# A change to a kernel

A Trainium2 kernel in Tile for eight cores. Each change is traced through the code before it is run; then its result is given, and at the end why.

## The inputs

From the reference program:

~~~python
D_MODEL = 1024
BATCH = 1
SEQ = 256
DEPTH = 2
DEC_BATCH = 1
DEC_SEQ = 256
PAST_LEN = 128
D_FF = 2816
CONF_WIDTH = D_MODEL
CONF_KERNEL = 31
SSD_EXPAND = 2
SSD_INNER = SSD_EXPAND * D_MODEL
SSD_HEAD_DIM = 64
SSD_HEADS = SSD_INNER // SSD_HEAD_DIM
SSD_GROUPS = 8
SSD_STATE = 128
SSD_CONV = 5
SSD_CHUNK = 128
SSD_CONV_DIM = SSD_INNER + 2 * SSD_GROUPS * SSD_STATE
N_IN = 2 * CONF_WIDTH + SSD_INNER + SSD_CONV_DIM + 2 * SSD_HEADS + 2 * D_MODEL
EPS = 1e-6
kernel_name = "hybrid_conformer_ssd_gated_encoder"
~~~

The reference program's inputs, by name, type and shape, before any split over the cores:

~~~text
x_prompt: bfloat16 [1, 256, 1024]
x_sample: bfloat16 [1, 256, 1024]
ffn1_norm: bfloat16 [2, 1024]
ffn1_w_up: bfloat16 [2, 1024, 5632]
ffn1_w_down: bfloat16 [2, 2816, 1024]
mix_norm: bfloat16 [2, 1024]
w_in: bfloat16 [2, 1024, 10304]
gate_bias: bfloat16 [2, 2048]
conf_dw_w: bfloat16 [2, 31, 1024]
conf_dw_b: bfloat16 [2, 1024]
conf_ln_g: bfloat16 [2, 1024]
conf_ln_b: bfloat16 [2, 1024]
conf_w_out: bfloat16 [2, 1024, 1024]
ssd_conv_w: bfloat16 [2, 5, 4096]
ssd_conv_b: bfloat16 [2, 4096]
ssd_dt_bias: bfloat16 [2, 2, 32]
ssd_A_log: bfloat16 [2, 2, 32]
ssd_D: bfloat16 [2, 32]
ssd_norm: bfloat16 [2, 2048]
ssd_w_out: bfloat16 [2, 2048, 1024]
w_o: bfloat16 [2, 1024, 1024]
ffn2_norm: bfloat16 [2, 1024]
ffn2_w_up: bfloat16 [2, 1024, 5632]
ffn2_w_down: bfloat16 [2, 2816, 1024]
final_norm: bfloat16 [1024]
~~~

## The kernel

This version passes the check below. Parts that the changes do not touch are left out, as marked.

~~~python
from concourse import mybir
import concourse.bass as bass
BF = mybir.dt.bfloat16
F32 = mybir.dt.float32
AF = mybir.ActivationFunctionType
ALU = mybir.AluOpType
AX = mybir.AxisListType
C8 = ("core_a", "core_b", "hbm")
GROUPS = [list(range(8))]
EPS = 1e-6
NL = 2
N = 256
Q = 128
FS = 352
TP = (128, 128, 96)
ROWS = {}
_n = 0
for _name, _cnt in (("dw", 31), ("dwb", 1), ("lng", 1), ("lnb", 1), ("n1", 1), ("n2", 1),
                    ("ga", 1), ("gb", 1), ("cw", 20), ("cb", 4), ("sn", 2), ("D", 2), ("fn", 1)):
    ROWS[_name] = _n
    _n += _cnt
NROWS = _n
# ... lines 23 to 40 left out
class Kern:
    def __init__(self, tc, ins, outs, const, wpool, big, work, ps, dram=None):
        self.tc, self.nc, self.ins, self.outs = tc, tc.nc, ins, outs
        self.const, self.wpool, self.big, self.work, self.ps = const, wpool, big, work, ps
    def setup_consts(self):
        nc, const = self.nc, self.const
        self.pid = nc.sync.partition_id()
        g = nc.gpsimd
        def tri(name, op, cm, st, fill_else=0.0):
            t = const.tile([128, 128], BF, name=name)
            g.memset(t[:], 1.0)
            g.affine_select(out=t[:], in_=t[:], pattern=[[st, 128]], compare_op=op, fill=0.0, base=0,
                            channel_multiplier=cm)
            return t
        self.ident = const.tile([128, 128], BF, name="ident")
# ... lines 56 to 62 left out
        self.ones = const.tile([128, 128], BF, name="ones")
        nc.vector.memset(self.ones[:], 1.0)
        self.mhalf = const.tile([128, 8], F32, name="mhalf")
        nc.vector.memset(self.mhalf[:], -0.5)
    def load_x(self, s):
        nc, const = self.nc, self.const
        x = self.ins["x_prompt" if s == 0 else "x_sample"]
        if s == 0:
            xt = self.wpool.tile([128, 2, 1024], BF, name="xt0", tag="sw", bufs=1)
        else:
            xt = self.wpool.tile([128, 2, 1024], BF, name="xt1", tag="d31", bufs=2)
        nc.sync.dma_start(out=xt[:], in_=x[0].rearrange("(c p) d -> p c d", p=128))
        return xt
    def load_xs(self, s):
        x = self.ins["x_prompt" if s == 0 else "x_sample"]
        xs = self.const.tile([128, 2, 128], BF, name=f"xs{s}")
        self.nc.sync.dma_start(out=xs[:], in_=x[0].rearrange("(c p) d -> p c d", p=128)[:, :, bass.ds(self.pid * 128, 128)])
        return xs
    def load_g8(self):
        g8 = self.const.tile([8, 128], BF, name="g8")
        self.nc.sync.dma_start(out=g8[:], in_=self.ins["ffn1_norm"][0].rearrange("(k p) -> k p", k=8))
        self.g8 = g8
        self.nm0 = self.const.tile([128, NL], BF, name="nm0")
        self.nm = self.const.tile([128, NL], F32, name="nm")
        self.nc.sync.dma_start(out=self.nm0[:], in_=self.ins["mix_norm"][:].rearrange("l c -> c l"))
    def vec_thunks(self):
        nc, const, ins, pid = self.nc, self.const, self.ins, self.pid
        v = const.tile([128, NL, 128], BF, name="vecs")
        dtb = const.tile([128, NL, 8], BF, name="dtb")
        al = const.tile([128, NL, 8], BF, name="al")
        self.dtb, self.vec_raw, self.al = dtb, v, al
        R = ROWS
        def row(r, n=1):
            return v[r:r + n, :, :]
        out = []
        def add(dst, src):
            out.append((0.1, lambda: [nc.sync.dma_start(out=dst, in_=src)]))
# ... lines 100 to 119 left out
    def prep_g8(self):
        nc = self.nc
        pt = self.ps.tile([128, 8], BF, name="g8ps", tag="ms")
        nc.tensor.transpose(pt[:], self.g8[:], self.ident[0:8, 0:8])
        self.g8T = self.const.tile([128, 8], F32, name="g8T")
        nc.vector.tensor_copy(self.g8T[:], pt[:])
        nc.vector.tensor_copy(self.nm[:], self.nm0[:])
    def prep_vecs(self):
        nc, const = self.nc, self.const
        self.vec = []
        for l in range(NL):
            pt = self.ps.tile([128, NROWS + 1], BF, name=f"vps{l}", tag="ms")
            nc.tensor.transpose(pt[:, 0:NROWS], self.vec_raw[0:NROWS, l, :], self.ident[0:NROWS, 0:NROWS])
            t = const.tile([128, NROWS], F32, name=f"vecT{l}")
            nc.vector.tensor_copy(t[:], pt[:, 0:NROWS])
            h = const.tile([128, 2], F32, name=f"hgb{l}")
            nc.vector.tensor_scalar(h[:], t[:, ROWS["ga"]:ROWS["ga"] + 2], 0.5, None, op0=ALU.mult)
            self.vec.append((t, h))
        ea = const.tile([128, NL, 8], F32, name="ea")
        nc.scalar.activation(ea[:], self.al[:], AF.Exp)
        self.A = const.tile([128, NL, 8], F32, name="A")
        nc.vector.tensor_scalar(self.A[:], ea[:], -1.0, None, op0=ALU.mult)
    def diag_thunks(self, l):
        nc = self.nc
        t, _ = self.vec[l]
        d31 = self.wpool.tile([128, 31, 128], BF, name=f"d31_{l}", tag="d31", bufs=2)
        d5 = self.wpool.tile([128, 20, 128], BF, name=f"d5_{l}", tag="d5", bufs=2)
# ... lines 147 to 156 left out
    def ffn_thunks(self, l, f):
        nc, ins, pid = self.nc, self.ins, self.pid
        up = self.wpool.tile([128, 8, 2 * FS], BF, name=f"up{l}{f}", tag="up", bufs=2)
        dn = self.wpool.tile([128, 8, 3, 128], BF, name=f"dn{l}{f}", tag="dn", bufs=2)
# ... lines 161 to 175 left out
    def win_thunks(self, l):
        pid = self.pid
        w = self.wpool.tile([128, 8, 776], BF, name=f"win{l}", tag="win", bufs=1)
        return self.col_thunks(l, "win", w, ((0.45, 768, 4, pid * 4 + 8192), (0.45, 772, 4, pid * 4 + 8224),
                                             (1.56, 0, 256, pid * 256 + 4096), (1.46, 256, 128, pid * 128 + 6144),
                                             (1.46, 384, 128, pid * 128 + 7168), (1.46, 640, 128, pid * 128 + 1024),
                                             (1.46, 512, 128, pid * 128)))
    def wing_thunks(self, l):
        pid = self.pid
        w = self.wpool.tile([128, 8, 512], BF, name=f"wing{l}", tag="wing", bufs=1)
        return self.col_thunks(l, "wing", w, ((1.56, 0, 256, pid * 256 + 2048), (1.46, 256, 128, pid * 128 + 8256),
                                              (1.46, 384, 128, pid * 128 + 9280)))
    def col_thunks(self, l, key, w, cols):
        nc = self.nc
        self.win[(key, l)] = w
        src = self.ins["w_in"][l].rearrange("(k p) c -> p k c", p=128)
        out = []
        for cost, c0, n, off in cols:
            for k in range(0, 8, 4):
                out.append((cost / 2, lambda k=k, c0=c0, n=n, off=off: [nc.sync.dma_start(
                    out=w[:, k:k + 4, c0:c0 + n], in_=src[:, k:k + 4, bass.ds(off, n)])]))
        return out
    def out_thunks(self, l):
        nc, ins = self.nc, self.ins
        cw = self.wpool.tile([128, 8, 128], BF, name=f"cw{l}", tag="cw", bufs=1)
        sw = self.wpool.tile([128, 16, 128], BF, name=f"sw{l}", tag="sw", bufs=1)
        wo = self.wpool.tile([128, 8, 128], BF, name=f"wo{l}", tag="wo", bufs=1)
        self.wout[l] = (cw, sw, wo)
        out = [(1.46, lambda: [nc.sync.dma_start(out=cw[:], in_=ins["conf_w_out"][l].rearrange("(k p) c -> p k c", p=128))])]
        for h in range(2):
            out.append((1.46, lambda h=h: [nc.sync.dma_start(
                out=sw[:, 8 * h:8 * h + 8, :],
                in_=ins["ssd_w_out"][l].rearrange("(k p) c -> p k c", p=128)[:, 8 * h:8 * h + 8, :])]))
        out.append((1.46, lambda: [nc.sync.dma_start(out=wo[:], in_=ins["w_o"][l].rearrange("(k p) c -> p k c", p=128))]))
        return out
    def gather(self, dst, src):
        cc = self.cc
        sem = cc.sems[self.nsem]
        self.nsem += 1
        inc = cc.remote_dma_broadcast_einops(dst, src, remote_sem=sem, repeat="R p f -> S p R f")
        cc.wait_inc(sem, inc, acquire=[dst])
    def alloc_stream(self, s):
        big = self.big
        st = {}
        st["xall"] = big.tile([128, 8, N], BF, name=f"xall{s}")
        st["ssall"] = big.tile([128, 8, 2], F32, name=f"ssall{s}")
        hb = big.tile([128, 24 * N], BF, name=f"hb{s}")
        st["hb"] = hb
        st["hall"] = [hb[:, t * 8 * N:(t + 1) * 8 * N].rearrange("p (r n) -> p r n", r=8) for t in range(3)]
        st["vall"] = st["hall"][2]
        st["mall"] = big.tile([128, 8, N], BF, name=f"mall{s}")
        st["sall"] = big.tile([128, 8, 4], F32, name=f"sall{s}")
        st["res"] = big.tile([128, N], F32, name=f"res{s}")
        st["xp"] = big.tile([128, 4, N + 4], BF, name=f"xp{s}")
        st["vp"] = big.tile([128, N + 30], BF, name=f"vp{s}")
        nc = self.nc
        nc.gpsimd.memset(st["xp"][:], 0.0)
        nc.gpsimd.memset(st["vp"][:], 0.0)
        return st
    def first_x(self, s, xt):
        nc, st = self.nc, self.st[s]
        xn = self.work.tile([128, 8, N], BF, name="xn", tag=f"xn{s}")
        pts = []
        for c in range(2):
            pt = self.ps.tile([128, 8, 128], BF, name="xtp", tag="mm")
            for k in range(8):
                nc.tensor.transpose(pt[:, k, :], xt[:, c, k * 128:(k + 1) * 128], self.ident[:])
            pts.append(pt)
        for k in (0, 4):
            for c in range(2):
                nc.vector.tensor_tensor(xn[:, k:k + 4, c * 128:(c + 1) * 128], pts[c][:, k:k + 4, :],
                                        self.g8T[:, k:k + 4].unsqueeze(2).to_broadcast([128, 4, 128]), op=ALU.mult)
        st["xn"] = xn
    def first_r(self, s, xt):
        nc, st = self.nc, self.st[s]
        ss = self.work.tile([128, 2], F32, name="ss0", tag="ss0", bufs=2)
        junk = self.work.tile([128, 1024], BF, name="junk", tag="junk", bufs=2)
        for c in range(2):
            nc.scalar.activation(junk[:], xt[:, c, :], AF.Square, accum_out=ss[:, c:c + 1])
        st["r"] = self.rsqrt(ss[:], 1.0 / 1024, 2)
    def first_res(self, s, xs):
        nc, st = self.nc, self.st[s]
        pr = self.ps.tile([128, 2, 128], BF, name="xsp", tag="ms")
        for c in range(2):
            nc.tensor.transpose(pr[:, c, :], xs[:, c, :], self.ident[:])
        nc.vector.tensor_copy(st["res"][:], pr[:].rearrange("p c f -> p (c f)"))
    def rsqrt(self, ss, scale, n, dtype=F32):
        nc = self.nc
        t = self.work.tile([128, n], F32, name="rt", tag=f"rt{n}", bufs=2)
        nc.vector.tensor_scalar(t[:], ss, scale, EPS, op0=ALU.mult, op1=ALU.add)
        r = self.work.tile([128, n], dtype, name="rr", tag="rr" if dtype == F32 else "rrb", bufs=4)
        nc.gpsimd.tensor_tensor(r[:], t[:], self.mhalf[:, 0:n], op=ALU.pow)
        return r
    def rowbc(self, out, col):
        self.mm(out, col.to_broadcast([128, 128]), self.ident[:], start=True, stop=True)
    def mm(self, *a, **k):
        r = self.nc.tensor.matmul(*a, **k)
        self.last_mm = r
        return r
    def send_x(self, s, gvec, final=False):
        nc, st = self.nc, self.st[s]
        e = self.vt[s]
        sq = self.work.tile([128, N], BF, name="sq", tag="sq", bufs=2)
        nc.scalar.activation(sq[:], st["res"][:], AF.Square)
        pay = self.work.tile([128, N], BF, name="pay", tag=f"pay{s}")
        if final:
            xb = self.work.tile([128, N], BF, name="fxb", tag="sq", bufs=2)
# ... lines 283 to 287 left out
        pss = self.ps.tile([128, 2], F32, name="pss", tag="ms")
        for c in range(2):
            self.mm(pss[:, c:c + 1], sq[:, c * 128:(c + 1) * 128], self.ones[:, 0:1], start=True, stop=True)
        if final:
            pt = self.ps.tile([128, 2, 128], BF, name="fps", tag="ms")
            for c in range(2):
                nc.tensor.transpose(pt[:, c, :], xb[:, c * 128:(c + 1) * 128], self.ident[:])
        pay2 = self.work.tile([128, 2], F32, name="pay2", tag=f"payss{s}")
        nc.vector.tensor_copy(pay2[:], pss[:])
        self.gather(st["ssall"][:], pay2[:])
        if final:
            nc.vector.tensor_copy(pay[:], pt[:].rearrange("p c f -> p (c f)"))
            self.gather(st["xall"][:], pay[:])
        st["xn"] = st["xall"]
        st["xrdy"], st["rrdy"] = (e if not final else self.vt[s]) + 4.5, self.vt[s] + 3.8
        st["r"] = None
    def recv_r(self, s, dtype=F32):
        nc, st = self.nc, self.st[s]
        if st["r"] is None:
            red = self.work.tile([128, 2], F32, name="red", tag="red", bufs=2)
            nc.vector.tensor_reduce(red[:], st["ssall"][:].rearrange("p r c -> p c r"), axis=AX.X, op=ALU.add)
            st["r"] = self.rsqrt(red[:], 1.0 / 1024, 2, dtype)
        return st["r"]
    def make_rbc(self, s, rb):
        pr = self.ps.tile([128, N], F32, name="prx", tag="ms")
        for c in range(2):
            self.rowbc(pr[:, c * 128:(c + 1) * 128], rb[:, c:c + 1])
        rbc = self.work.tile([128, N], F32, name="rbc", tag=f"rbc{s}")
        self.nc.scalar.copy(rbc[:], pr[:])
        return rbc
    def at(self, s, when):
        return max(0.0, when - self.vt[s])
    def ffn(self, s, l, f):
        nc, st = self.nc, self.st[s]
        tt = nc.vector.tensor_tensor
        yield self.at(s, st["xrdy"]), 1.6, 2
        self.need(("f", l, f))
        up, dn = self.wf[(l, f)]
        xn = st["xn"]
        pm3 = self.ps.tile([128, 2, 2, 96], F32, name="pm3", tag="mm")
        w3 = up[:].rearrange("p k (ab f) -> p k ab f", ab=2)[:, :, :, 256:352]
        for c in range(2):
            for k in range(8):
                self.mm(pm3[:, c], xn[:, k, c * 128:(c + 1) * 128], w3[:, k], start=(k == 0), stop=(k == 7))
        yield self.at(s, st["rrdy"]), 0, 0, "silu"
        r = self.recv_r(s)
        rb = self.work.tile([128, 2], BF, name="rb", tag="rb", bufs=2)
        nc.vector.tensor_copy(rb[:], r[:])
        s3 = self.work.tile([128, 2, 96], BF, name="s3", tag="s3", bufs=2)
        h3 = self.work.tile([128, 2, 96], BF, name="h3", tag="h3", bufs=2)
        for c in range(2):
            nc.scalar.activation(s3[:, c, :], pm3[:, c, 0, :], AF.Silu, scale=r[:, c:c + 1])
            nc.vector.scalar_tensor_tensor(h3[:, c, :], pm3[:, c, 1, :], r[:, c:c + 1], s3[:, c, :], op0=ALU.mult, op1=ALU.mult)
        rbr = max(st["rrdy"], self.vt[s]) + 1.0
        e = {}
        rbc = None
        for t in range(2):
            yield (0.0, 2.1, 1 - t, "silu")
            pm = self.ps.tile([128, 2, N], F32, name="pm", tag="mm")
            for ab in range(2):
                cols = up[:, :, ab * FS:ab * FS + 256].rearrange("p k (c t) -> p k t c", t=2)[:, :, t, :]
                for k in range(8):
                    self.mm(pm[:, ab, :], cols[:, k, :], xn[:, k, :], start=(k == 0), stop=(k == 7))
            if t == 0:
                yield self.at(s, rbr), 0.3, 0, "silu"
                rbc = self.make_rbc(s, rb)
                pt = self.ps.tile([128, 2, 128], BF, name="h3t", tag="ms")
                for c in range(2):
                    nc.tensor.transpose(pt[0:96, c, :], h3[:, c, :], self.ident[:])
                h = self.work.tile([128, N], BF, name="h", tag=f"h{s}2")
                nc.vector.tensor_copy(h[0:96, :], pt[0:96].rearrange("p c n -> p (c n)"))
                self.gather(st["hall"][2][0:96, :, :], h[0:96, :])
                e[2] = self.vt[s] - 0.7
            e[t] = self.vt[s]
            sa = self.work.tile([128, N], BF, name="sa", tag="sa", bufs=2)
            tt(sa[:], pm[:, 0, :], rbc[:], op=ALU.mult)
            nc.scalar.activation(sa[:], sa[:], AF.Silu)
            sb = self.work.tile([128, N], BF, name="sb", tag="sb", bufs=2)
            tt(sb[:], pm[:, 1, :], rbc[:], op=ALU.mult)
            h = self.work.tile([128, N], BF, name="h", tag=f"h{s}{t}")
            tt(h[:], sb[:], sa[:], op=ALU.mult)
            self.gather(st["hall"][t][:], h[:])
        e[0] += 0.5
        pd = None
        i = 0
        for t in (2, 0, 1):
            yield self.at(s, e[t] + 4.5), 1.05, 1
            P = TP[t]
            if pd is None:
                pd = self.ps.tile([128, N], F32, name="pd", tag="acc")
            for r in range(8):
                self.mm(pd[:], dn[0:P, r, t, :], st["hall"][t][0:P, r, :], start=(i == 0), stop=(i == 23))
                i += 1
        self.done(("f", l, f), s)
        nc.vector.scalar_tensor_tensor(st["res"][:], pd[:], 0.5, st["res"][:], op0=ALU.mult, op1=ALU.add)
    def proj(self, out, s, l, col, key="win"):
        w, xn = self.win[(key, l)], self.st[s]["xn"]
        for k in range(8):
            self.mm(out, w[:, k, col:col + 128], xn[:, k, :], start=(k == 0), stop=(k == 7))
    def mixer(self, s, l):
        nc, st, work = self.nc, self.st[s], self.work
        tt = nc.vector.tensor_tensor
        yield self.at(s, st["xrdy"]), 2.1, 4
        self.need(("win", l))
        self.need("vec")
        w, xn = self.win[("win", l)], st["xn"]
        vec, hgb = self.vec[l]
        xp = st["xp"]
        xc = work.tile([128, 4, N], BF, name="xc", tag=f"xc{s}")
        def proj2(c0, c1, tag="mm"):
            pm = self.ps.tile([128, 2, N], F32, name="pm", tag=tag)
            self.proj(pm[:, 0, :], s, l, c0)
            self.proj(pm[:, 1, :], s, l, c1)
            return pm
        def evict(out, pm):
            tt(out, pm, rbc[:].unsqueeze(1).to_broadcast([128, 2, N]), op=ALU.mult)
        pm1 = proj2(256, 384)
        if l == 0 and s == 0:
            self.push(("wing", 0), self.wing_thunks(0))
            self.push(("out", 0), self.out_thunks(0))
            self.push(("f", 0, 2), self.ffn_thunks(0, 2))
            self.push(("f", 1, 1), self.ffn_thunks(1, 1))
        yield self.at(s, st["rrdy"]), 0.3, 0
        pdt = self.ps.tile([128, 2, 8], F32, name="pdt", tag="ms")
        for c in range(2):
            for k in range(8):
                self.mm(pdt[:, c, :], xn[:, k, c * 128:(c + 1) * 128], w[:, k, 768:776], start=(k == 0), stop=(k == 7))
        r = self.recv_r(s)
        rb = work.tile([128, 2], BF, name="rb", tag="rb", bufs=2)
        nc.vector.tensor_copy(rb[:], r[:])
        tr = work.tile([128, 2, 8], F32, name="dtr", tag=f"dtr{s}")
        for c in range(2):
            nc.vector.scalar_tensor_tensor(tr[:, c, :], pdt[:, c, :], r[:, c:c + 1], self.dtb[:, l, :], op0=ALU.mult, op1=ALU.add)
        ab = work.tile([128, 2, 8], F32, name="dab", tag=f"dab{s}")
        nc.vector.scalar_tensor_tensor(ab[:], tr[:], -1.0, tr[:], op0=ALU.mult, op1=ALU.min)
        yield self.at(s, st["rrdy"] + 1.6), 0.15, 0
        rbc = self.make_rbc(s, rb)
        evict(xp[:, 2:4, 2:2 + N], pm1[:])
        yield 0, 0, 0, "lock"
        nc.scalar.preload_act_table_set("natural_log_exp_and_others")
        ex = work.tile([128, 2, 8], F32, name="dex", tag="dex", bufs=2)
        nc.scalar.activation(ex[:], ab[:], AF.Exp)
        ln = work.tile([128, 2, 8], F32, name="dln", tag="dln", bufs=2)
        nc.scalar.activation(ln[:], ex[:], AF.Ln, bias=1.0)
        lk = self.vt[s]
        yield 0, 2.1, 3
        pm0 = proj2(0, 128)
        dt = work.tile([128, 2, 8], F32, name="dt", tag=f"dt{s}")
        nc.vector.scalar_tensor_tensor(dt[:], tr[:], 0.0, ln[:], op0=ALU.max, op1=ALU.add)
        a = work.tile([128, 2, 8], BF, name="a", tag=f"a{s}")
        tt(a[:], dt[:], self.A[:, l, :].unsqueeze(1).to_broadcast([128, 2, 8]), op=ALU.mult)
        X = {}
        def mkX(d, c):
            t = work.tile([128, 4, 128], BF, name="X", tag=f"X{d}{c}")
            mask = self.p_ge_f if d else self.p_le_f
            tt(t[:], mask[:].unsqueeze(1).to_broadcast([128, 4, 128]),
               a[:, c, 4 * d:4 * d + 4].unsqueeze(2).to_broadcast([128, 4, 128]), op=ALU.mult)
            X[(d, c)] = t
        mkX(0, 0)
        mkX(1, 0)
        evict(xp[:, 0:2, 2:2 + N], pm0[:])
        mkX(0, 1)
        mkX(1, 1)
        ex0 = lk + 3.8
        yield 0, 2.1, 3
        pgl = proj2(512, 640, tag="acc")
        self.done(("win", l), s)
        glu = work.tile([128, 2, N], BF, name="glu", tag="glu", bufs=2)
        def acol(d, c):
            return a[:, c, 4 * d:4 * d + 4].unsqueeze(2).to_broadcast([128, 4, 128])
        plan = (
            ((0, 0), ((self.p_gt_f, (0, 0)), (self.p_lt_f, (1, 0)))),
            ((1, 0), ((self.p_lt_f, acol(1, 1)), (self.ones, (1, 0)))),
            ((0, 1), ((self.p_gt_f, acol(0, 0)), (self.ones, (0, 1)))),
            ((1, 1), ((self.p_gt_f, (0, 1)), (self.p_lt_f, (1, 1)))),
        )
        G = [work.tile([128, 4, N], BF, name="G", tag=f"G{j}") for j in range(2)]
        yield self.at(s, ex0), 2.1, 3
        for (j, i), pair in plan:
            pe = self.ps.tile([128, 4, 128], F32, name="pe", tag="mm")
            for n, (lt, rhs) in enumerate(pair):
                self.mm(pe[:], lt[:], X[rhs][:] if isinstance(rhs, tuple) else rhs, start=(n == 0), stop=(n == 1))
            nc.scalar.activation(G[j][:, :, i * 128:(i + 1) * 128], pe[:], AF.Exp)
        nc.scalar.preload_act_table_set("silu_and_others")
        vp = st["vp"]
        evict(glu[:], pgl[:])
        tg = work.tile([128, N], BF, name="tg", tag="tg", bufs=2)
        nc.scalar.activation(tg[:], glu[:, 1, :], AF.Tanh, scale=0.5)
        nc.vector.scalar_tensor_tensor(vp[:, 15:15 + N], tg[:], 1.0, glu[:, 0, :], op0=ALU.add, op1=ALU.mult)
        yield 0, 2.6, 3, "unlock"
        self.need(("diag", l))
        d31, d5 = self.diag[l]
        for tp in (1, 0):
            pc = self.ps.tile([128, 2, N], F32, name="pc", tag="mm")
            for j in range(2):
                t = 2 * tp + j
                for k in range(5):
                    self.mm(pc[:, j, :], d5[:, t * 5 + k, :], xp[:, t, k:k + N], start=(k == 0), stop=(k == 4))
            for j in range(2):
                t = 2 * tp + j
                nc.scalar.activation(xc[:, t, :], pc[:, j, :], AF.Silu, bias=vec[:, ROWS["cb"] + t:ROWS["cb"] + t + 1])
        yield 0, 2.1, 3
        pc = self.ps.tile([128, N], F32, name="pc31", tag="cv")
        for k in range(16):
            self.mm(pc[:], d31[:, k, :], vp[:, k:k + N], start=(k == 0), stop=False)
        yield 0, 0.6, 2
        pS = self.ps.tile([128, 2, N], F32, name="pS", tag="mm")
        for j in range(2):
            self.mm(pS[:, j, :], xc[:, 2, j * 128:(j + 1) * 128], xc[:, 3, :], start=True, stop=True)
        px = self.ps.tile([128, 2, 4, 64], BF, name="px", tag="ms")
        for c in range(2):
            for t in range(2):
                nc.tensor.transpose(px[:, c, 2 * t:2 * t + 2, :].rearrange("p a b -> p (a b)"), xc[:, t, c * 128:(c + 1) * 128], self.ident[:])
        Sm = work.tile([128, 768], BF, name="Sm", tag="Sm")
        tt(Sm[:, 0:128], pS[:, 0, 0:128], self.p_le_f[:], op=ALU.mult)
        nc.scalar.copy(Sm[:, 128:256], pS[:, 0, 128:256])
        tt(Sm[:, 256:384], pS[:, 0, 0:128], self.p_ge_f[:], op=ALU.mult)
        nc.scalar.copy(Sm[:, 384:512], pS[:, 1, 0:128])
        tt(Sm[:, 512:640], pS[:, 1, 128:256], self.p_ge_f[:], op=ALU.mult)
        tt(Sm[:, 640:768], pS[:, 1, 128:256], self.p_le_f[:], op=ALU.mult)
        xd = []
        for c in range(2):
            for d in range(2):
                xx = work.tile([128, 4, 64], BF, name="xd", tag=f"xd{c}{d}")
                tt(xx[:], px[:, c], dt[:, c, 4 * d:4 * d + 4].unsqueeze(2).to_broadcast([128, 4, 64]), op=ALU.mult)
                xd.append(xx)
        yield 0, 2.0, 2
        for k in range(16, 31):
            self.mm(pc[:], d31[:, k, :], vp[:, k:k + N], start=False, stop=(k == 30))
        b = vec[:, ROWS["dwb"]:ROWS["dwb"] + 1]
        cv = work.tile([128, N], BF, name="cvv", tag=f"cvv{s}")
        nc.scalar.activation(cv[:], pc[:], AF.Identity, bias=b)
        cq = work.tile([128, N], BF, name="cq", tag="sq", bufs=2)
        nc.scalar.activation(cq[:], pc[:], AF.Square, bias=b)
        F0 = work.tile([128, 4, N], BF, name="F0", tag="F0")
        B0 = work.tile([128, 4, 128], BF, name="B0", tag="B0")
        B1 = work.tile([128, 4, N], BF, name="B1", tag="B1")
        F1 = work.tile([128, 4, 128], BF, name="F1", tag="F1")
        def sb(lo, n):
            return Sm[:, lo:lo + n].unsqueeze(1).to_broadcast([128, 4, n])
        tt(F0[:], G[0][:], sb(0, 256), op=ALU.mult)
        yield 0.0, 1.1, 1
        self.need(("wing", l))
        pz = self.ps.tile([128, 2, N], F32, name="pz", tag="mm")
        self.proj(pz[:, 0, :], s, l, 0, "wing")
        yield 0.0, 0.1, 0
        pss = self.ps.tile([128, 4], F32, name="pst", tag="ms")
        for c in range(2):
            self.mm(pss[:, c:c + 1], cv[:, c * 128:(c + 1) * 128], self.ones[:, 0:1], start=True, stop=True)
            self.mm(pss[:, 2 + c:3 + c], cq[:, c * 128:(c + 1) * 128], self.ones[:, 0:1], start=True, stop=True)
        sp = work.tile([128, 4], F32, name="sp", tag=f"sp{s}")
        nc.vector.tensor_copy(sp[:], pss[:])
        self.gather(st["sall"][:], sp[:])
        lnr = self.vt[s] + 3.7
        tt(B0[:], G[0][:, :, 0:128], sb(256, 128), op=ALU.mult)
        tt(B1[:], G[1][:], sb(384, 256), op=ALU.mult)
        tt(F1[:], G[1][:, :, 128:256], sb(640, 128), op=ALU.mult)
        yr = self.vt[s] + 2.8
        yield 0, 1.1, 2
        self.proj(pz[:, 1, :], s, l, 128, "wing")
        yield self.at(s, yr), 1.6, 1, "silu"
        py = self.ps.tile([128, 2, N], F32, name="py", tag="mm")
        for h in range(4):
            o, t = 64 * (h % 2), h // 2
            dst = py[o:o + 64, t, :]
            mm = self.mm
            mm(dst, xd[0][:, h, :], F0[:, h, :], start=True, stop=False, skip_group_check=True)
            mm(dst, xd[3][:, h, :], B1[:, h, :], start=False, stop=False, skip_group_check=True)
            mm(dst[:, 0:128], xd[1][:, h, :], B0[:, h, :], start=False, stop=False, skip_group_check=True)
            mm(dst[:, 128:256], xd[2][:, h, :], F1[:, h, :], start=False, stop=True, skip_group_check=True)
        zr = work.tile([128, 2, N], BF, name="zr", tag="zr")
        sz = work.tile([128, 2, N], BF, name="sz", tag=f"sz{s}")
        evict(zr[:], pz[:])
        nc.scalar.activation(sz[:], zr[:], AF.Silu)
        v = work.tile([128, 2, N], F32, name="v", tag=f"v{s}")
        vsq = work.tile([128, 2, N], BF, name="vsq", tag="vsq")
        for t in range(2):
            nc.vector.scalar_tensor_tensor(v[:, t, :], xc[:, t, :], vec[:, ROWS["D"] + t:ROWS["D"] + t + 1], py[:, t, :],
                                           op0=ALU.mult, op1=ALU.add)
        tt(v[:], v[:], sz[:], op=ALU.mult)
        nc.scalar.activation(vsq[:], v[:], AF.Square)
        vr = self.vt[s] + 2.2
        yield self.at(s, lnr), 0, 0
        red = work.tile([128, 4], F32, name="red4", tag="red4", bufs=2)
        nc.vector.tensor_reduce(red[:], st["sall"][:].rearrange("p r c -> p c r"), axis=AX.X, op=ALU.add)
        m = work.tile([128, 4], F32, name="mean", tag="mean", bufs=2)
        nc.vector.tensor_scalar(m[:], red[:], 1.0 / 1024, None, op0=ALU.mult)
        m2 = work.tile([128, 2], F32, name="m2", tag="m2", bufs=2)
        tt(m2[:], m[:, 0:2], m[:, 0:2], op=ALU.mult)
        var = work.tile([128, 2], F32, name="var", tag="var", bufs=2)
        tt(var[:], m[:, 2:4], m2[:], op=ALU.subtract)
        nc.vector.tensor_scalar(var[:], var[:], 0.0, EPS, op0=ALU.max, op1=ALU.add)
        q = work.tile([128, 4], BF, name="q4", tag="q4", bufs=2)
        nc.gpsimd.tensor_tensor(q[:, 0:2], var[:], self.mhalf[:, 0:2], op=ALU.pow)
        gt = work.tile([128, 2, N], BF, name="gt", tag=f"gt{s}")
        st["gt"] = gt
        yield 0, 1.1, 2, "silu"
        pg = self.ps.tile([128, 2, N], F32, name="pg", tag="mm")
        self.proj(pg[:, 0, :], s, l, 256, "wing")
        nc.vector.scalar_tensor_tensor(q[:, 2:4], m[:, 0:2], -1.0, q[:, 0:2], op0=ALU.mult, op1=ALU.mult)
        yield self.at(s, vr), 0.1, 0
        pss = self.ps.tile([128, 2], F32, name="pgn", tag="ms")
        for c in range(2):
            for t in range(2):
                self.mm(pss[:, c:c + 1], vsq[:, t, c * 128:(c + 1) * 128], self.ones[:, 0:1], start=(t == 0), stop=(t == 1))
        r = self.rsqrt(pss[:], 1.0 / 256, 2, BF)
        gr = self.vt[s] + 2.0
        yield self.at(s, lnr + 2.8), 0.6, 0, "silu"
        pb = self.ps.tile([128, 4, 128], F32, name="pb", tag="ms")
        for j in range(4):
            self.rowbc(pb[:, j, :], q[:, j:j + 1])
        pbf = pb[:].rearrange("p a b -> p (a b)")
        u = work.tile([128, N], F32, name="lnu", tag="lnu", bufs=2)
        tt(u[:], cv[:], pbf[:, 0:N], op=ALU.mult)
        tt(u[:], u[:], pbf[:, N:2 * N], op=ALU.add)
        vv = work.tile([128, N], BF, name="vv", tag=f"vv{s}")
        nc.scalar.activation(vv[:], u[:], AF.Silu, bias=vec[:, ROWS["lnb"]:ROWS["lnb"] + 1],
                             scale=vec[:, ROWS["lng"]:ROWS["lng"] + 1])
        self.gather(st["vall"], vv[:])
        st["vrdy"] = self.vt[s] + 1.3 + 3.2
        yield self.at(s, gr), 0.3, 0
        pr = self.ps.tile([128, N], F32, name="prg", tag="ms")
        for c in range(2):
            self.rowbc(pr[:, c * 128:(c + 1) * 128], r[:, c:c + 1])
        yn = work.tile([128, 2, N], BF, name="yn", tag=f"yn{s}")
        for t in range(2):
            nc.vector.scalar_tensor_tensor(yn[:, t, :], v[:, t, :], vec[:, ROWS["sn"] + t:ROWS["sn"] + t + 1], pr[:],
                                           op0=ALU.mult, op1=ALU.mult)
            self.gather(st["hall"][t], yn[:, t, :])
        st["yrdy"] = self.vt[s] + 0.8 + 3.2
        yield 0, 1.1, 3, "silu"
        self.proj(pg[:, 1, :], s, l, 384, "wing")
        self.done(("wing", l), s)
        evict(zr[:], pg[:])
        for j in range(2):
            nc.scalar.activation(gt[:, j, :], zr[:, j, :], AF.Tanh, bias=hgb[:, j:j + 1], scale=0.5)
    def mix_out(self, s, l):
        nc, st, work = self.nc, self.st[s], self.work
        self.need(("out", l))
        cw, sw, wo = self.wout[l]
        gt = st["gt"]
        yield self.at(s, st["vrdy"]), 1.05, 1
        po = [self.ps.tile([128, N], F32, name="po", tag=tg) for tg in ("acc",)]
        for r in range(8):
            self.mm(po[0][:], cw[:, r, :], st["vall"][:, r, :], start=(r == 0), stop=(r == 7))
        m = work.tile([128, 2, N], F32, name="m", tag="m")
        nc.vector.scalar_tensor_tensor(m[:, 0, :], gt[:, 0, :], 1.0, po[0][:], op0=ALU.add, op1=ALU.mult)
        yield self.at(s, st["yrdy"]), 1.05, 1
        po.append(self.ps.tile([128, N], F32, name="po", tag="acc"))
        for t in range(2):
            if t == 1:
                yield self.at(s, st["yrdy"] + 1.5), 1.05, 0
            for r in range(8):
                self.mm(po[1][:], sw[:, 2 * r + t, :], st["hall"][t][:, r, :], start=(t == 0 and r == 0), stop=(t == 1 and r == 7))
        nc.vector.scalar_tensor_tensor(m[:, 1, :], gt[:, 1, :], 1.0, po[1][:], op0=ALU.add, op1=ALU.mult)
        mb = work.tile([128, N], BF, name="mb", tag=f"mb{s}")
        nc.vector.tensor_tensor(mb[:], m[:, 0, :], m[:, 1, :], op=ALU.add)
        self.gather(st["mall"][:], mb[:])
        yield 4.1, 1.05, 0
        pd = self.ps.tile([128, N], F32, name="pd", tag="acc")
        for r in range(8):
            self.mm(pd[:], wo[:, r, :], st["mall"][:, r, :], start=(r == 0), stop=(r == 7))
        self.done(("out", l), s)
        nc.vector.scalar_tensor_tensor(st["res"][:], pd[:], 0.5, st["res"][:], op0=ALU.mult, op1=ALU.add)
    def fin_out(self, s):
        nc, st, work = self.nc, self.st[s], self.work
        yield self.at(s, st["rrdy"]), 0, 0
        r = self.recv_r(s)
        yield self.at(s, st["rrdy"] + 0.7), 0, 0
        xb = st["xall"][:].rearrange("p r (c f) -> p r c f", c=2)
        for c in range(2):
            o = work.tile([128, 1024], BF, name="o", tag="junk", bufs=2)
            nc.vector.tensor_scalar(o[:].rearrange("p (r f) -> p r f", r=8), xb[:, :, c, :], r[:, c:c + 1], None, op0=ALU.mult)
            nc.sync.dma_start(out=self.outs[s][0, c * 128:(c + 1) * 128, :], in_=o[:])
    def stream(self, s, xt, xs):
        vec = lambda l, n: self.vec[l][0][:, ROWS[n]:ROWS[n] + 1]
        st = self.st[s]
        for l in range(NL):
            yield from self.ffn(s, l, 1)
# ... lines 667 to 676 left out
    def push(self, key, thunks):
        for i, (c, fn) in enumerate(thunks):
            self.dmaq.append((key, c, fn))
    def pop_dma(self):
        key, c, fn = self.dmaq.pop(0)
        insts = fn()
        if self.last_mm is not None:
            for d in insts:
                self.tc.add_manual_dep(d.ins, self.last_mm.ins.name,
                                       mybir.DependencyInfo(mybir.DependencyClass.Sync, mybir.DependencyReason.DATA), reason="pace")
        return c
    def need(self, key):
        while any(k == key for k, _, _ in self.dmaq):
            self.pop_dma()
        if key == "vec" and self.vec is None:
            self.prep_vecs()
            for l in range(NL):
                for q, th in zip((self.vq, self.gq), self.diag_thunks(l)):
                    q.extend((("diag", l), c, fn) for c, fn in th)
        for q in (self.vq, self.gq):
            while any(k == key for k, _, _ in q):
                q.pop(0)[2]()
    def done(self, key, s):
        self.finished.setdefault(key, set()).add(s)
        if len(self.finished[key]) == 2:
            k = key[0]
            if key == ("f", 0, 2):
                self.push(("f", 1, 2), self.ffn_thunks(1, 2))
            elif key == ("win", 0):
                self.push(("win", 1), self.win_thunks(1))
            elif key == ("wing", 0):
                self.push(("wing", 1), self.wing_thunks(1))
            elif key == ("out", 0):
                self.push(("out", 1), self.out_thunks(1))
# ... lines 711 to 729 left out
    def run(self):
# ... lines 731 to 735 left out
        self.st = [self.alloc_stream(0), self.alloc_stream(1)]
# ... lines 737 to 739 left out
        for _ in range(4):
# ... lines 741 to 754 left out
        wm = self.ps.tile([128, 2, 128], F32, name="wm", tag="ms")
# ... lines 756 to 760 left out
        with self.tc.collective(replica_groups=GROUPS, shared_outs=shared, sems=72) as cc:
# ... lines 762 to 764 left out
            for s in range(2):
                self.st[s]["xrdy"] = self.st[s]["rrdy"] = 0.0
            nxt = [next(gens[0]), None]
            ready = [0.0, 0.0]
            t, lock, started = 0.0, None, False
            count = 0
            while any(g is not None for g in gens):
# ... lines 772 to 779 left out
                cand = [s for s in range(2) if gens[s] is not None and nxt[s] is not None]
                if lock is not None:
                    free = [s for s in cand if not (s != lock and len(nxt[s]) > 3 and nxt[s][3] in ("silu", "lock"))]
                    cand = free or cand
                rdy = [s for s in cand if ready[s] <= t + 1e-6]
# ... lines 785 to 793 left out
                kind = nxt[s][3] if len(nxt[s]) > 3 else None
                if kind == "lock":
                    lock = s
                elif kind == "unlock":
                    lock = None
                cost = nxt[s][1]
                if cost > 0:
# ... lines 801 to 810 left out
def kernel(tc, ins, outs):
    with (
        tc.sbuf_pool(name="const", bufs=1) as const,
        tc.sbuf_pool(name="wts", bufs=1) as wpool,
        tc.sbuf_pool(name="big", bufs=1) as big,
        tc.sbuf_pool(name="work", bufs=1) as work,
        tc.psum_pool(name="ps", bufs=2) as ps,
    ):
        ET = mybir.EngineType
        k = Kern(tc, ins, outs, const, wpool, big, work, _Psum(ps))
        with tc.manual_schedule(engines={ET.PE, ET.Activation, ET.DVE, ET.Pool, ET.SP}):
            k.run()
class _Psum:
    BUFS = {"mm": 3, "cv": 1, "acc": 2, "ms": 2}
    def __init__(self, pool):
        self.pool = pool
    def tile(self, shape, dtype, name, tag):
        return self.pool.tile(shape, dtype, name=name, tag=tag, bufs=self.BUFS[tag])
~~~

## The check

Each version is built for the chip and then run in the instruction-level simulator with its race detector on. The run must end, and the outputs must be finite and agree with the reference within bounds. A version can fail by a data race, a semaphore race, a deadlock, NaN or inf, wrong values, a read of memory that it has not written, or a refusal by the build. The simulator fills memory that was never written with NaN and refuses most reads of bytes that still belong to an earlier tile. Tile gives a tile its slot at its first write; tiles of one tag take their slots in the order in which the code first writes them, while other ready work may be reordered; a deadlock over slots is found when the kernel is built.

## Change 1, to the kernel above

~~~diff
--- before.py
+++ after.py
@@ -234,7 +234,9 @@
         return st
     def first_x(self, s, xt):
         nc, st = self.nc, self.st[s]
-        xn = self.work.tile([128, 8, N], BF, name="xn", tag=f"xn{s}")
+        if s == 0:
+            self.xnf = self.wpool.tile([128, 2, 8, N], BF, name="xnf", tag="wing", bufs=1)
+        xn = self.xnf[:, s]
         pts = []
         for c in range(2):
             pt = self.ps.tile([128, 8, 128], BF, name="xtp", tag="mm")
@@ -329,7 +331,7 @@
         for c in range(2):
             for k in range(8):
                 self.mm(pm3[:, c], xn[:, k, c * 128:(c + 1) * 128], w3[:, k], start=(k == 0), stop=(k == 7))
-        yield self.at(s, st["rrdy"]), 0, 0, "silu"
+        yield self.at(s, st["rrdy"]), 0, 0
         r = self.recv_r(s)
         rb = self.work.tile([128, 2], BF, name="rb", tag="rb", bufs=2)
         nc.vector.tensor_copy(rb[:], r[:])
@@ -342,14 +344,14 @@
         e = {}
         rbc = None
         for t in range(2):
-            yield (0.0, 2.1, 1 - t, "silu")
+            yield (0.0, 2.1, 1 - t)
             pm = self.ps.tile([128, 2, N], F32, name="pm", tag="mm")
             for ab in range(2):
                 cols = up[:, :, ab * FS:ab * FS + 256].rearrange("p k (c t) -> p k t c", t=2)[:, :, t, :]
                 for k in range(8):
                     self.mm(pm[:, ab, :], cols[:, k, :], xn[:, k, :], start=(k == 0), stop=(k == 7))
             if t == 0:
-                yield self.at(s, rbr), 0.3, 0, "silu"
+                yield self.at(s, rbr), 0.3, 0
                 rbc = self.make_rbc(s, rb)
                 pt = self.ps.tile([128, 2, 128], BF, name="h3t", tag="ms")
                 for c in range(2):
@@ -423,12 +425,13 @@
         yield self.at(s, st["rrdy"] + 1.6), 0.15, 0
         rbc = self.make_rbc(s, rb)
         evict(xp[:, 2:4, 2:2 + N], pm1[:])
-        yield 0, 0, 0, "lock"
+        yield 0, 0, 0
         nc.scalar.preload_act_table_set("natural_log_exp_and_others")
         ex = work.tile([128, 2, 8], F32, name="dex", tag="dex", bufs=2)
         nc.scalar.activation(ex[:], ab[:], AF.Exp)
         ln = work.tile([128, 2, 8], F32, name="dln", tag="dln", bufs=2)
         nc.scalar.activation(ln[:], ex[:], AF.Ln, bias=1.0)
+        nc.scalar.preload_act_table_set("silu_and_others")
         lk = self.vt[s]
         yield 0, 2.1, 3
         pm0 = proj2(0, 128)
@@ -438,7 +441,7 @@
         tt(a[:], dt[:], self.A[:, l, :].unsqueeze(1).to_broadcast([128, 2, 8]), op=ALU.mult)
         X = {}
         def mkX(d, c):
-            t = work.tile([128, 4, 128], BF, name="X", tag=f"X{d}{c}")
+            t = work.tile([128, 4, 128], BF, name="X", tag=f"X{d}{c}_{s}")
             mask = self.p_ge_f if d else self.p_le_f
             tt(t[:], mask[:].unsqueeze(1).to_broadcast([128, 4, 128]),
                a[:, c, 4 * d:4 * d + 4].unsqueeze(2).to_broadcast([128, 4, 128]), op=ALU.mult)
@@ -461,8 +464,9 @@
             ((0, 1), ((self.p_gt_f, acol(0, 0)), (self.ones, (0, 1)))),
             ((1, 1), ((self.p_gt_f, (0, 1)), (self.p_lt_f, (1, 1)))),
         )
-        G = [work.tile([128, 4, N], BF, name="G", tag=f"G{j}") for j in range(2)]
+        G = [work.tile([128, 4, N], BF, name="G", tag=f"G{j}_{s}") for j in range(2)]
         yield self.at(s, ex0), 2.1, 3
+        nc.scalar.preload_act_table_set("exp_and_others")
         for (j, i), pair in plan:
             pe = self.ps.tile([128, 4, 128], F32, name="pe", tag="mm")
             for n, (lt, rhs) in enumerate(pair):
@@ -474,7 +478,7 @@
         tg = work.tile([128, N], BF, name="tg", tag="tg", bufs=2)
         nc.scalar.activation(tg[:], glu[:, 1, :], AF.Tanh, scale=0.5)
         nc.vector.scalar_tensor_tensor(vp[:, 15:15 + N], tg[:], 1.0, glu[:, 0, :], op0=ALU.add, op1=ALU.mult)
-        yield 0, 2.6, 3, "unlock"
+        yield 0, 2.6, 3
         self.need(("diag", l))
         d31, d5 = self.diag[l]
         for tp in (1, 0):
@@ -498,7 +502,7 @@
         for c in range(2):
             for t in range(2):
                 nc.tensor.transpose(px[:, c, 2 * t:2 * t + 2, :].rearrange("p a b -> p (a b)"), xc[:, t, c * 128:(c + 1) * 128], self.ident[:])
-        Sm = work.tile([128, 768], BF, name="Sm", tag="Sm")
+        Sm = work.tile([128, 768], BF, name="Sm", tag=f"Sm{s}")
         tt(Sm[:, 0:128], pS[:, 0, 0:128], self.p_le_f[:], op=ALU.mult)
         nc.scalar.copy(Sm[:, 128:256], pS[:, 0, 128:256])
         tt(Sm[:, 256:384], pS[:, 0, 0:128], self.p_ge_f[:], op=ALU.mult)
@@ -508,7 +512,7 @@
         xd = []
         for c in range(2):
             for d in range(2):
-                xx = work.tile([128, 4, 64], BF, name="xd", tag=f"xd{c}{d}")
+                xx = work.tile([128, 4, 64], BF, name="xd", tag=f"xd{c}{d}_{s}")
                 tt(xx[:], px[:, c], dt[:, c, 4 * d:4 * d + 4].unsqueeze(2).to_broadcast([128, 4, 64]), op=ALU.mult)
                 xd.append(xx)
         yield 0, 2.0, 2
@@ -519,17 +523,23 @@
         nc.scalar.activation(cv[:], pc[:], AF.Identity, bias=b)
         cq = work.tile([128, N], BF, name="cq", tag="sq", bufs=2)
         nc.scalar.activation(cq[:], pc[:], AF.Square, bias=b)
-        F0 = work.tile([128, 4, N], BF, name="F0", tag="F0")
-        B0 = work.tile([128, 4, 128], BF, name="B0", tag="B0")
-        B1 = work.tile([128, 4, N], BF, name="B1", tag="B1")
-        F1 = work.tile([128, 4, 128], BF, name="F1", tag="F1")
+        F0, B1 = G
+        B0 = work.tile([128, 4, 128], BF, name="B0", tag=f"X00_{s}")
+        F1 = work.tile([128, 4, 128], BF, name="F1", tag=f"X11_{s}")
         def sb(lo, n):
             return Sm[:, lo:lo + n].unsqueeze(1).to_broadcast([128, 4, n])
+        tt(B0[:], G[0][:, :, 0:128], sb(256, 128), op=ALU.mult)
         tt(F0[:], G[0][:], sb(0, 256), op=ALU.mult)
         yield 0.0, 1.1, 1
         self.need(("wing", l))
-        pz = self.ps.tile([128, 2, N], F32, name="pz", tag="mm")
-        self.proj(pz[:, 0, :], s, l, 0, "wing")
+        sz = work.tile([128, 2, N], BF, name="sz", tag=f"sz{s}")
+        def zproj(j):
+            pz = self.ps.tile([128, N], F32, name="pz", tag="mm")
+            self.proj(pz[:], s, l, 128 * j, "wing")
+            zr = work.tile([128, N], BF, name="zr", tag="zr", bufs=2)
+            tt(zr[:], pz[:], rbc[:], op=ALU.mult)
+            nc.scalar.activation(sz[:, j, :], zr[:], AF.Silu)
+        zproj(0)
         yield 0.0, 0.1, 0
         pss = self.ps.tile([128, 4], F32, name="pst", tag="ms")
         for c in range(2):
@@ -539,13 +549,12 @@
         nc.vector.tensor_copy(sp[:], pss[:])
         self.gather(st["sall"][:], sp[:])
         lnr = self.vt[s] + 3.7
-        tt(B0[:], G[0][:, :, 0:128], sb(256, 128), op=ALU.mult)
+        tt(F1[:], G[1][:, :, 128:256], sb(640, 128), op=ALU.mult)
         tt(B1[:], G[1][:], sb(384, 256), op=ALU.mult)
-        tt(F1[:], G[1][:, :, 128:256], sb(640, 128), op=ALU.mult)
         yr = self.vt[s] + 2.8
         yield 0, 1.1, 2
-        self.proj(pz[:, 1, :], s, l, 128, "wing")
-        yield self.at(s, yr), 1.6, 1, "silu"
+        zproj(1)
+        yield self.at(s, yr), 1.6, 1
         py = self.ps.tile([128, 2, N], F32, name="py", tag="mm")
         for h in range(4):
             o, t = 64 * (h % 2), h // 2
@@ -555,12 +564,8 @@
             mm(dst, xd[3][:, h, :], B1[:, h, :], start=False, stop=False, skip_group_check=True)
             mm(dst[:, 0:128], xd[1][:, h, :], B0[:, h, :], start=False, stop=False, skip_group_check=True)
             mm(dst[:, 128:256], xd[2][:, h, :], F1[:, h, :], start=False, stop=True, skip_group_check=True)
-        zr = work.tile([128, 2, N], BF, name="zr", tag="zr")
-        sz = work.tile([128, 2, N], BF, name="sz", tag=f"sz{s}")
-        evict(zr[:], pz[:])
-        nc.scalar.activation(sz[:], zr[:], AF.Silu)
         v = work.tile([128, 2, N], F32, name="v", tag=f"v{s}")
-        vsq = work.tile([128, 2, N], BF, name="vsq", tag="vsq")
+        vsq = work.tile([128, 2, N], BF, name="vsq", tag=f"vsq{s}")
         for t in range(2):
             nc.vector.scalar_tensor_tensor(v[:, t, :], xc[:, t, :], vec[:, ROWS["D"] + t:ROWS["D"] + t + 1], py[:, t, :],
                                            op0=ALU.mult, op1=ALU.add)
@@ -581,9 +586,14 @@
         nc.gpsimd.tensor_tensor(q[:, 0:2], var[:], self.mhalf[:, 0:2], op=ALU.pow)
         gt = work.tile([128, 2, N], BF, name="gt", tag=f"gt{s}")
         st["gt"] = gt
-        yield 0, 1.1, 2, "silu"
-        pg = self.ps.tile([128, 2, N], F32, name="pg", tag="mm")
-        self.proj(pg[:, 0, :], s, l, 256, "wing")
+        yield 0, 1.1, 2
+        def gproj(j):
+            pg = self.ps.tile([128, N], F32, name="pg", tag="mm")
+            self.proj(pg[:], s, l, 256 + 128 * j, "wing")
+            gr_ = work.tile([128, N], BF, name="gr", tag="zr", bufs=2)
+            tt(gr_[:], pg[:], rbc[:], op=ALU.mult)
+            nc.scalar.activation(gt[:, j, :], gr_[:], AF.Tanh, bias=hgb[:, j:j + 1], scale=0.5)
+        gproj(0)
         nc.vector.scalar_tensor_tensor(q[:, 2:4], m[:, 0:2], -1.0, q[:, 0:2], op0=ALU.mult, op1=ALU.mult)
         yield self.at(s, vr), 0.1, 0
         pss = self.ps.tile([128, 2], F32, name="pgn", tag="ms")
@@ -592,7 +602,7 @@
                 self.mm(pss[:, c:c + 1], vsq[:, t, c * 128:(c + 1) * 128], self.ones[:, 0:1], start=(t == 0), stop=(t == 1))
         r = self.rsqrt(pss[:], 1.0 / 256, 2, BF)
         gr = self.vt[s] + 2.0
-        yield self.at(s, lnr + 2.8), 0.6, 0, "silu"
+        yield self.at(s, lnr + 2.8), 0.6, 0
         pb = self.ps.tile([128, 4, 128], F32, name="pb", tag="ms")
         for j in range(4):
             self.rowbc(pb[:, j, :], q[:, j:j + 1])
@@ -615,12 +625,9 @@
                                            op0=ALU.mult, op1=ALU.mult)
             self.gather(st["hall"][t], yn[:, t, :])
         st["yrdy"] = self.vt[s] + 0.8 + 3.2
-        yield 0, 1.1, 3, "silu"
-        self.proj(pg[:, 1, :], s, l, 384, "wing")
+        yield 0, 1.1, 3
+        gproj(1)
         self.done(("wing", l), s)
-        evict(zr[:], pg[:])
-        for j in range(2):
-            nc.scalar.activation(gt[:, j, :], zr[:, j, :], AF.Tanh, bias=hgb[:, j:j + 1], scale=0.5)
     def mix_out(self, s, l):
         nc, st, work = self.nc, self.st[s], self.work
         self.need(("out", l))
@@ -630,7 +637,7 @@
         po = [self.ps.tile([128, N], F32, name="po", tag=tg) for tg in ("acc",)]
         for r in range(8):
             self.mm(po[0][:], cw[:, r, :], st["vall"][:, r, :], start=(r == 0), stop=(r == 7))
-        m = work.tile([128, 2, N], F32, name="m", tag="m")
+        m = work.tile([128, 2, N], F32, name="m", tag=f"m{s}")
         nc.vector.scalar_tensor_tensor(m[:, 0, :], gt[:, 0, :], 1.0, po[0][:], op0=ALU.add, op1=ALU.mult)
         yield self.at(s, st["yrdy"]), 1.05, 1
         po.append(self.ps.tile([128, N], F32, name="po", tag="acc"))
~~~

### Trace

1. The hunks, in order.
- `first_x`: tags `xn0`/`xn1` go; one `xnf` [128,2,8,256] BF takes `wpool` tag `wing`.
- `ffn`: three "silu" labels dropped.
- `mixer`: "lock" and "unlock" dropped; `silu_and_others` preloaded after Ln and `exp_and_others` before the G loop.
- Tags `X{d}{c}`, `G{j}`, `Sm`, `xd{c}{d}`, `vsq`, `m` become per stream.
- `F0, B1 = G` in place; `B0` takes `X00_{s}`, `F1` takes `X11_{s}`.
- `pz` and `pg` become [128,N] PSUM tiles in `zproj`/`gproj`; `zr` becomes two 512-byte buffers shared with `gr`.

2. `xnf` shape. It is 2·8·256·2 = 8192 bytes; the `wing` weights are 8·512·2 = 8192. `self.xnf[:, s]` is [128,8,256], indexed later as `xn[:, k, :]` and `xn[:, k, c*128:...]`, as before. `first_x` writes k=0..3 and 4..7 for both c, so all bytes of each half are written. The order of the two `first_x` calls is in `run`, left out; stream 1 needs stream 0's object.

3. Does `wing0` overwrite `xnf` while stream 1 still reads it? The DMA thunks are pushed in `mixer` at `l == 0 and s == 0`. The slot passes to `wing0` only after every accessor of `xnf`. So the danger is a wait cycle: stream 0's `zproj(0)` on PE ahead of stream 1's last `xn` read. Stream 1's layer-0 first FFN has `xrdy = rrdy = 0.0` and reads `xn` through its t=1 product. Stream 0 must first finish its own FFN, with gather delays of 4.5, then projections, `lk + 3.8`, both convolutions. In that time stream 1's reads fit, though the chooser is left out. The `pace` edge points to an already emitted matmul, so it adds no cycle by itself.

4. Space, added in bytes with 32-byte rounding.
- Change: X +4096, G +4096, Sm +1536, xd +2048, vsq +1024, m +2048 = 14848. Removed: xn 8192, F0/B0/B1/F1 6144 = 14336. Net +512.
- `wts`: up 22528, dn 12288, d31 15872, d5 10240, win 12416, wing 8192, cw 2048, sw 4096, wo 2048 = 89728.
- `big`: 24352 per stream, 48704.
- `work`: large tiles 68096, small ones 1664 = 69760.
- `const`, printed names and four masks: 4288.
- Sum 212480. The Trainium skill's SBUF page gives about 208 KiB usable, 212992 bytes. Only a few hundred bytes remain, and unseen tiles in the omitted lines could use them. It fits on the printed lines, narrowly.

5. PSUM. `_Psum.BUFS` totals 3+1+2+2 = 8 banks. `pz` and `pg` are 1024 bytes each, under one bank. Each has one accumulation group, k=0 start to k=7 stop, and is consumed at once by `tt`. VectorE reads one PSUM input and SBUF `rbc`, which is legal.

6. Is the in-place rewrite of G safe? The code now writes `tt(B0[:], G[0][:, :, 0:128], ...)` before `tt(F0[:], G[0][:], ...)`, and `F1` from `G[1][:, :, 128:256]` before `B1`. So both side products read raw exponentials. The in-place operands coincide exactly, element by element. `tensor_tensor` has no 2-port mode in the skill's DVE page, so no half-split applies. Scales are unchanged: F0 Sm[0:256], B0 256:384, B1 384:640, F1 640:768.

7. `B0` in `X00_s`. X(0,0) is read by the first plan entry; X(1,1) by the last. Both matmuls precede `B0` and `F1` in the code. First writes in the tag run X(l0), B0(l0), X(l1), B0(l1); each predecessor's readers are earlier in PE order. No cycle there.

8. Without the lock, are shared objects mixed? X, G, Sm, xd are now per stream. `glu`, `tg` have two buffers and are consumed within one segment. `ln` (`dln`, two buffers) crosses one yield, one per stream. `rb`, `h3`, `q4`, `mean` each have at most one live tile per stream against two buffers. `zr` and `gr` are written and read in the same call.

9. Activation tables. Between the natural-log preload and the added silu preload no yield occurs; likewise from the exp preload through four Exp activations to the silu preload. A stream switch happens only at a yield, so no Silu or Tanh of another segment falls between one of these preloads and the silu preload after it. ScalarE is strict FIFO in the skill. `prep_vecs`' Exp is partly unseen, but its code is not altered.

10. PSUM deadlock: `pc31` has tag `cv`, one buffer, held across two yields. If stream 1 emitted its first 16 taps before stream 0's taps 16..30, PE would block for ever. After stream 0's first half its next segments carry wait 0 and priority 2; stream 1's conv and `pc31` carry 3. Urgent short steps (`pss`, `rrdy`) carry 0, which suggests lower is preferred, so stream 0 would finish first. The chooser lines are left out, so this remains the softest place.

11. Other held PSUM tiles. `pm1` can be live in both streams: two of three `mm`, one left to cycle. `pm3` or `pm` plus the other's `pm1` also makes two; `pz` and `pg` are no longer held. `pgl` in both streams fills `acc` with two, and a stream in that place allocates no other `acc` before its evict. No closed cycle found.

12. Value check for the split tiles. `sz[:, j, :]` uses wing columns 0 and 128; `gt[:, j, :]` uses 256 and 384 with `hgb[:, j:j+1]`. Same columns and biases as the removed lines; `v *= sz` comes after both `zproj` calls. `rbc{s}` is not rewritten until the next FFN of that stream.

13. Weighing. No wrong value, race or unwritten read follows. Remaining risks are the narrow space margin and the unlocked order around `cv` and `xnf`/`wing`. The riskiest new access is F0 over G[0], closed by `tt(B0[:], G[0][:, :, 0:128], sb(256, 128), op=ALU.mult)` standing before it. A pass is the forecast.

Verdict before the run: it passes the check (chance of passing: 73 in 100).

### Result

The version passed the check.

## Why change 1 passed

A near version deadlocked:

~~~text
concourse.bass_interp.DeadlockException: Deadlock detected!
Tile pe_932 (needed by I-933, InstMatmult from kernel.py::272) is waiting for a slot of tag 'mm' of pool 'ps' (bufs=3); all of that tag's slots are held by pe_920, pe_924, pe_928.
Tile G_887 (needed by I-923, InstActivation from kernel.py::472) is waiting for a slot of tag 'G0' of pool 'work' (bufs=1); all of that tag's slots are held by G_856.
If the tiles on a line above must be live at the same time, raise bufs= for their tag or give some of them another tag.
Core 0, ins I-927, InstActivation from kernel.py::472 deadlocked waiting for instruction I-923, InstActivation from kernel.py::472 to start in instruction I-927
[cut]
~~~

From that version to this one (the hunks that bear on the fault; 10 others are left out):

~~~diff
--- before.py
+++ after.py
@@ -463,5 +465,5 @@
             ((1, 1), ((self.p_gt_f, (0, 1)), (self.p_lt_f, (1, 1)))),
         )
-        G = [work.tile([128, 4, N], BF, name="G", tag=f"G{j}") for j in range(2)]
+        G = [work.tile([128, 4, N], BF, name="G", tag=f"G{j}_{s}") for j in range(2)]
         yield self.at(s, ex0), 2.1, 3
         nc.scalar.preload_act_table_set("exp_and_others")
~~~

The easiest break was the Exp loop once "lock" and "unlock" were gone, because both streams can then stand between writing and consuming G. `G = [work.tile(..., tag=f"G{j}_{s}") ...]` keeps it right.

The near version still had `tag=f"G{j}"`, with one buffer. Its lock lines are not printed, but the added `exp_and_others` preload already stands there, so it had probably dropped the lock too. Its message says that G_887, needed by I-923, waits for tag 'G0' held by G_856. Meanwhile pe_932, needed by I-933, waits for 'mm', whose three slots pe_920, pe_924 and pe_928 hold.

The plan makes four `pe` tiles, and each is released by the Exp that writes G. The first Exp cannot start, so the first matmul into the fourth `pe` cannot either. G_856 is the other stream's tile: a stream makes one pair of `G` per layer, and 856 and 887 are too close for two layers of one stream. Its readers `tt(F0[:], G[0][:], sb(0, 256), ...)` and B0 need Sm, and Sm needs the `pS` matmuls, which likely stand behind I-933 on PE. That closes the cycle.

The rule is in the message: tiles live together need more buffers or other tags. With a tag per stream, the next writer of a G slot is the same stream's next layer, emitted after its `py` matmuls. In the kernel before the change the lock kept the other stream's labelled segments out until "unlock"; the rest of its protection rests on the chooser, partly left out.

On a chip. No chip run of this version is shown, and a pass in the simulator leaves that open.

The trace in hindsight. The forecast was right. Step 8 decided it, with "X, G, Sm, xd are now per stream", but it closed there without following the Exp, 'mm' and Sm cycle that the near version ran into. Step 13 put the weight on F0 written over G[0] instead.

The space sum recounts to 212480 bytes, just below the about 208 KiB usable.

Steps 2, 3 and 10 rested on left-out lines of `run`, step 10 also on a guess about priorities, and step 4's total on printed names only. The result settles, for the built order, that the kernel fits, that `xnf` yields to `wing`, and that the one 'cv' buffer does not deadlock.

To carry over. When a change removes a lock that kept two interleaved streams apart, check each one-buffer tag whose tile lives across a yield: its slot must not be freed only by matmuls queued behind work that waits for that slot.
